# A change to a kernel

A Trainium2 kernel in Tile. Each change is traced through the code before it is run; then its result is given, and at the end why.

## The inputs

From the reference program:

~~~python
D_MODEL = 1024
BATCH = 1
SEQ = 2048
DEPTH = 1
GRID_W = 64
CTX_LEN = 256
D_MIX = D_MODEL
CONV_CH = D_MIX // 2
CONV_WIDTH = 31
N_HEADS = 8
HEAD_DIM = (D_MIX - CONV_CH) // N_HEADS
ATTN_W = N_HEADS * HEAD_DIM
NA_ROWS = 8
NA_COLS = 16
QB_W = 16
KB_W = 32
N_EXPERTS = 16
D_EXPERT = 2048
EC_FACTOR = 2
N_MOD = 6
EPS = 1e-6
NEG_INF = -1e30
W_IN_COLS = 2 * CONV_CH + 3 * ATTN_W
kernel_name = 'hybrid_conformer_natten_ec_dit'
_drawn_inputs = setup_inputs
def setup_inputs(seed: int = 0) -> dict:
    key = jax.random.key(seed)
    ks = jax.random.split(key, 21)
    f32 = jnp.float32
    def nrm(k, shape, scale):
        return jax.random.normal(k, shape, f32) * scale
    return {
        'x': nrm(ks[0], (BATCH, SEQ, D_MODEL), 1.0),
        'c': nrm(ks[1], (BATCH, D_MODEL), 1.0),
        'ctx': nrm(ks[2], (BATCH, CTX_LEN, D_MODEL), 1.0),
        'c_ctx': nrm(ks[3], (D_MODEL,), 1.0),
        'w_mod': nrm(ks[4], (DEPTH, D_MODEL, N_MOD * D_MODEL), 0.5 * D_MODEL ** -0.5),
        'b_mod': nrm(ks[5], (DEPTH, N_MOD * D_MODEL), 0.02),
        'norm_mix_g': 1.0 + nrm(ks[6], (DEPTH, D_MODEL), 0.02),
        'w_in': nrm(ks[7], (DEPTH, D_MODEL, W_IN_COLS), D_MODEL ** -0.5),
        'conv_w': nrm(ks[8], (DEPTH, CONV_WIDTH, CONV_CH), CONV_WIDTH ** -0.5),
        'conv_b': nrm(ks[9], (DEPTH, CONV_CH), 0.02),
        'conv_ln_g': 1.0 + nrm(ks[10], (DEPTH, CONV_CH), 0.02),
        'conv_ln_b': nrm(ks[11], (DEPTH, CONV_CH), 0.02),
        'rpb': nrm(ks[12], (DEPTH, N_HEADS, 2 * NA_ROWS - 1, 2 * NA_COLS - 1), 0.1),
        'w_out': nrm(ks[13], (DEPTH, D_MIX, D_MODEL), D_MIX ** -0.5),
        'norm_ffn_g': 1.0 + nrm(ks[14], (DEPTH, D_MODEL), 0.02),
        'w_router': nrm(ks[15], (DEPTH, D_MODEL, N_EXPERTS), D_MODEL ** -0.5),
        'w_gate': nrm(ks[16], (DEPTH, N_EXPERTS, D_MODEL, D_EXPERT), D_MODEL ** -0.5),
        'w_up': nrm(ks[17], (DEPTH, N_EXPERTS, D_MODEL, D_EXPERT), D_MODEL ** -0.5),
        'w_down': nrm(ks[18], (DEPTH, N_EXPERTS, D_EXPERT, D_MODEL), D_EXPERT ** -0.5),
        'norm_final_g': 1.0 + nrm(ks[19], (D_MODEL,), 0.02),
    }
def setup_inputs(seed=0):
    import zlib
    import numpy as np
    out = dict(_drawn_inputs(seed))
    spreads = {}
    factors = {'ctx': 2.991,
     'b_mod': 4.056,
     'norm_mix_g': 8.0,
     'conv_b': 8.0,
     'conv_ln_g': 8.0,
     'conv_ln_b': 8.0,
     'rpb': 8.0,
     'norm_ffn_g': 8.0,
     'norm_final_g': 2.84}
    for name, (base, spread) in spreads.items():
        noise = np.random.default_rng([zlib.crc32(name.encode()), seed]).standard_normal(out[name].shape)
        drawn = base * np.exp(spread * noise) if base else spread * noise
        out[name] = jnp.asarray(drawn.astype(out[name].dtype))
    for name, factor in factors.items():
        out[name] = (out[name] * factor).astype(out[name].dtype)
    return out
~~~

## The kernel

This version passes the check below. Parts that the changes do not touch are left out, as marked.

~~~python
from contextlib import ExitStack
import numpy as np
import concourse.bass as bass
import concourse.bacc as bacc
import concourse.tile as tile
from concourse import mybir
from concourse.masks import make_identity
F32 = mybir.dt.float32
F32R = mybir.dt.float32r
BF16 = mybir.dt.bfloat16
F16 = mybir.dt.float16
I32 = mybir.dt.int32
AF = mybir.ActivationFunctionType
OP = mybir.AluOpType
AX = mybir.AxisListType
PSUM = bass.MemoryType.PSUM
P = 128
D = 1024
KT = D // P
T = 2048
NT = T // P
L = 256
TG = 512
NG = T // TG
CONV = 512
CW = 31
# ... lines 27 to 29 left out
ROWS = T // GW
E = 16
NE = E
F = 2048
CAP = 256
EPS = 1e-6
NEG = -1e30
RG = [(0, 3, "t"), (1, 4, "m"), (3, 4, "m"), (5, 3, "b")]
BAND0 = [0, 8, 24, 32]
BTYPE = [0, 1, 1, 2]
CY = 1.32
CTX0 = ("q", 0)
ALL = {mybir.EngineType.DVE, mybir.EngineType.PE, mybir.EngineType.Activation, mybir.EngineType.Pool, mybir.EngineType.SP}
MAIN = {mybir.EngineType.DVE, mybir.EngineType.PE, mybir.EngineType.Activation}
REG = 3
PIN = (2,)
ENG = {mybir.EngineType.Pool}
LAT = 0.8
LEAD = 0.0
# ... lines 49 to 52 left out
IN_ORDER = [(a[0], int(a[1])) for a in
            "g0 a0 q0 q1 g1 a1 q2 q3 k0 g2 a2 k1 k2 g3 a3 k3 v0 v1 v2 v3".split()]
COL0 = {"a": 0, "g": CONV, "q": 2 * CONV, "k": 2 * CONV + 512, "v": 2 * CONV + 1024}
def _bias_tables():
    c0 = np.clip(np.arange(GW) - 8, 0, GW - 16)
    r0 = np.clip(np.arange(ROWS) - 4, 0, ROWS - 8)
    rows, oks = [], []
    for g in (0, 1, 3):
        t0, nt, _ = RG[g]
        for n in (0, 1, 3):
            qr = 8 * g + np.arange(8)[:, None, None, None]
            qc = 16 * n + np.arange(16)[None, :, None, None]
            kr = 4 * t0 + np.arange(4 * nt)[None, None, :, None]
# ... lines 66 to 70 left out
            rows.append(i)
            oks.append(ok.reshape(P, -1))
    return rows, oks
def host_layout(x, c, ctx, c_ctx, w_mod, b_mod, norm_mix_g, w_in, conv_w, conv_b, conv_ln_g, conv_ln_b,
                rpb, w_out, norm_ffn_g, w_router, w_gate, w_up, w_down, norm_final_g):
    A = {}
# ... lines 77 to 82 left out
    A["wm2"] = f(wm[:, :, 2:6, :].transpose(2, 0, 1, 3))
    bm = b_mod[0].reshape(6, D)
    A["bm1"] = f(bm[0:2].reshape(16, P).T)
    A["bm2"] = f(bm[2:6])
    A["ng1"] = f(norm_mix_g[0].reshape(KT, P).T)
    A["ng2"] = f(norm_ffn_g[0:1])
    A["ngf"] = f(norm_final_g[None])
    A["w_in"] = f(np.stack([w_in[0][:, COL0[s] + P * j:COL0[s] + P * (j + 1)].reshape(KT, P, P).transpose(1, 0, 2)
                            for s, j in IN_ORDER]))
    A["conv_w"] = f(conv_w[0].T.reshape(4, P, CW).transpose(1, 0, 2))
# ... lines 93 to 96 left out
    for i, o in zip(idx, ok):
        b = np.where(o[None], rp[:, i], np.float32(NEG))
        parts.append(np.concatenate([b, np.zeros((H, P, L), np.float32)], -1))
# ... lines 100 to 109 left out
class Net:
    def __init__(self, nc, tc, A):
        self.nc, self.tc, self.A = nc, tc, A
        self.S = {}
        self.fill, self.due = [], []
        self.pe = self.dve = 0.0
    def scratch(self, name, shape, dt):
        if name in self.A:
            self.S[name] = self.A[name]
        else:
            self.S[name] = self.tc.dram_tile(shape, dt, name=name)
        return self.S[name]
    def consts(self, es):
        nc, tc, A = self.nc, self.tc, self.A
# ... lines 124 to 126 left out
        self.ones = p.tile([P, P], F32, name="ones")
        nc.vector.memset(self.ones, 1.0)
        k0 = p.tile([P, 4 * CW + 4], F32, name="k0")
        self.cwt, self.nhalf = k0[:, :4 * CW].rearrange("p (j w) -> p j w", j=4), k0[:, 4 * CW:]
        nc.vector.memset(self.nhalf, -0.5)
        k1 = p.tile([P, 16], F32, name="k1")
        self.cpt, self.three = k1[:, :12].rearrange("p (j w) -> p j w", j=4), k1[:, 12:]
        nc.vector.memset(self.three, 1.5)
        self.mx = p.tile([P, 2, NT // 2], F32, name="mx")
        self.epst = p.tile([P, 2], F32, name="epst")
        nc.vector.memset(self.epst, EPS)
        for n, s, dt in (("qh", [512, T], F32), ("ql", [512, T], F32), ("kh", [512, T + L], F32),
                         ("kl", [512, T + L], F32), ("vd", [T + L, H, 192], BF16), ("cd", [4, P, T], F32),
                         ("yd", [8, P, T], F32), ("rows", [4, D], F32), ("h2d", [T, D], F32),
                         ("acc", [T, D], F32)):
            self.scratch(n, s, dt)
    def pump(self):
        while self.due or (self.fill and self.dve + 1.2 < self.pe + LEAD):
            if self.due and (self.due[0][0] <= self.dve or not self.fill):
                if self.fill and self.due[0][0] > self.pe:
                    break
                t, cost, f = self.due.pop(0)
                f()
                self.dve = max(self.dve, t) + cost
            elif self.fill and self.dve + 1.2 < self.pe + LEAD:
                try:
                    self.dve += next(self.fill[0])
                except StopIteration:
                    self.fill.pop(0)
            else:
                break
        if not self.fill:
            self.dve = max(self.dve, self.pe)
    def later(self, t, cost, f):
        self.due.append((self.pe + t, cost, f))
        self.due.sort(key=lambda e: e[0])
    def drain(self):
        for _, _, f in self.due:
            f()
        self.due = []
        for f in self.fill:
            for _ in f:
                pass
        self.fill = []
    def rstd(self, ms, t, u):
        g = self.nc.gpsimd
        n = t.shape[-1]
        g.tensor_tensor(t, ms, self.nhalf[:, :n], op=OP.pow)
# ... lines 175 to 182 left out
    def split(self, full, hi, lo, eng=None):
        nc = self.nc
        nc.scalar.copy(hi, full)
        (eng or nc.vector).tensor_sub(lo, full, hi.bitcast(F32))
    def in_proj(self):
        nc, tc, A, S = self.nc, self.tc, self.A, self.S
        with ExitStack() as es:
# ... lines 190 to 198 left out
            cwt = self.cwt
            nc.gpsimd.dma_start(cwt, A["conv_w"])
            cpt = self.cpt
            nc.gpsimd.dma_start(cpt, A["conv_p"])
            sil = self.sil = kp.tile([P, KT, 2], F32, name="sil")
            nc.scalar.activation(sil, cct, AF.Silu)
# ... lines 205 to 207 left out
            self.split(sil, s4[:, :, 0:2], s4[:, :, 2:4])
            hT = []
            pool0 = es.enter_context(tc.tile_pool(name="p0", bufs=1, reuse_waits="tile"))
            XS, SS = {}, {}
            def x_load(g):
                ctx = g == NG
                src = A["ctx"] if ctx else A["x"][g * TG:(g + 1) * TG]
                nt = 2 if ctx else 4
                xs = XS[g] = []
                if g in (1, 2):
                    t = pool.tile([P, 4, D], F32, name="xb", tag=("hhi3", "hlo3")[g - 1])
                    xs += [t[:, i] for i in range(4)]
                elif g == 3:
                    for i in range(2):
                        b = pool0.tile([P, 2, D], F32, name="xb", tag="big", bufs=2)
                        xs += [b[:, 0], b[:, 1]]
                else:
                    for i in range(nt):
                        xs.append(pool0.tile([P, D], F32, name="xs", **(dict(tag="stage", bufs=3) if i < 2 else
                                                                        dict(tag="cacc", bufs=2))))
                SS[g] = kp.tile([P, 12], F32, name="ss", bufs=3)
                for i in range(nt):
                    m = nc.sync.dma_start(xs[i], src[i * P:(i + 1) * P])
                    if ctx and i == 0:
                        self.order(m, self.xlast)
                self.xlast = m
            def x_sq(g, i):
                nc.scalar.activation(junk, XS[g][i], AF.Square, accum_out=SS[g][:, i:i + 1])
            def x_rstd(g, h):
                a, b, c = [SS[g][:, 4 * q + 2 * h:4 * q + 2 * h + 2] for q in range(3)]
                nc.vector.tensor_scalar(a, a, 1.0 / D, EPS, op0=OP.mult, op1=OP.add)
                self.rlast = self.rstd(a, b, c)
            def x_scale(g, i):
                nc.vector.tensor_scalar(XS[g][i], XS[g][i], SS[g][:, 4 + i:5 + i], None, op0=OP.mult)
# ... lines 242 to 244 left out
            def x_tr(g, k):
                nt = len(XS[g])
                tp = ss0.tile([P, nt, P], F32, name="tp", tag="tp", bufs=2)
                for i in range(nt):
                    nc.tensor.transpose(tp[:, i, :], XS[g][i][:, k * P:(k + 1) * P], self.ident)
                return tp.rearrange("p a b -> p (a b)")
            def x_hi_lo(g, k, src):
                w = 1 if g == NG else 0
                hi, lo = HB[g]
                full = pool.tile([P, src.shape[-1]], F32, name="full", tag="ev", bufs=4)
                nc.scalar.activation(full, src, AF.Identity, bias=mcol[:, w, 0, k:k + 1], scale=a1[:, w, k:k + 1])
                nc.vector.tensor_copy(hi[:, k], full)
                nc.vector.tensor_sub(lo[:, k], full, hi[:, k].bitcast(F32))
            def ctx_steps():
                x_load(NG)
                yield 0
                for i in range(2):
                    x_sq(NG, i)
                yield 0
                x_rstd(NG, 0)
                yield 0.1
                for i in range(2):
                    x_scale(NG, i)
                    yield 1.1
                HB[NG] = [pool0.tile([P, KT, L], F32R, name=n, tag="big", bufs=2) for n in ("chi", "clo")]
                for k in range(KT):
                    x_hi_lo(NG, k, x_tr(NG, k))
                    yield 0.6
                hT.append(HB[NG])
            raws, wts = {}, {}
            def dma_w(ci):
                if ci < len(IN_ORDER):
                    raws[ci] = pool0.tile([P, KT, P], F32, name="wraw", bufs=1)
# ... lines 278 to 284 stand in the diff
                hi, lo = wts[ci] = wts.get(ci) or [pool0.tile([P, KT, P], F32R, name=n, bufs=2) for n in ("whi", "wlo")]
                if IN_ORDER[ci][0] == "q":
# ... lines 287 to 298 stand in the diff
            with tc.tile_pool(name="mod1", bufs=1) as mp, tc.tile_pool(name="psm", bufs=1, space=PSUM) as pm_:
                pm = [pm_.tile([4, 512], F32, name=f"pm{n}") for n in range(4)]
                wm = {}
                def wm_load(k):
                    wm[k] = mp.tile([P, 4, 512], F32, name="wm", bufs=3)
                    for n in range(0, 4, 2):
                        nc.sync.dma_start(wm[k][:, n:n + 2].rearrange("p a b -> p (a b)"), A["wm1"][k][:, n // 2])
                XT = []
                def x0_tr(k):
                    if k % 4 == 0:
                        XT.append(pool0.tile([P, 4, TG], F32, name="xt", tag="big", bufs=2))
                    src = x_tr(0, k)
                    nc.scalar.copy(XT[-1][:, k % 4], src)
                dma_w(0)
                todo = {0: [(split_w, 0)], 1: [(x0_tr, 0), (x0_tr, 1)], 2: [(x0_tr, 2), (x0_tr, 3), (dma_w, 1)],
                        3: [(x0_tr, 4), (x0_tr, 5)], 4: [(x0_tr, 6), (x0_tr, 7)], 5: [(split_w, 1)]}
# ... lines 315 to 342 left out
                for n in range(4):
                    if n % 2:
                        nc.vector.tensor_copy(mrow[n], pm[n])
                    else:
                        nc.scalar.copy(mrow[n], pm[n])
# ... lines 348 to 351 left out
                for w in range(2):
                    nc.vector.tensor_add(mcol[:, w].rearrange("p a k -> p (a k)"), pt[:, :, 2 + w], ms[:, :, w])
                    nc.vector.scalar_tensor_tensor(a1[:, w], mcol[:, w, 1], 1.0, ng1, op0=OP.add, op1=OP.mult)
            pool = es.enter_context(tc.tile_pool(name="p1", bufs=1, reuse_waits="tile"))
            mm_ = es.enter_context(tc.tile_pool(name="ps1b", bufs=1, space=PSUM, reuse_waits="tile"))
            pp = es.enter_context(tc.tile_pool(name="ps1c", bufs=1, space=PSUM, reuse_waits="tile"))
            HB = {}
            def h_alloc(g):
                HB[g] = [pool.tile([P, KT, TG], F32R, name=f"h{n}{g}", tag=f"h{n}{g}") for n in ("hi", "lo")]
            for g in range(3):
                h_alloc(g)
            def mod2(v):
# ... lines 364 to 403 stand in the diff
                    nc.tensor.matmul(ps, w[0][:, k, :], h[1][:, k, :], start=False, stop=False)
                    nc.tensor.matmul(ps, w[1][:, k, :], h[0][:, k, :], start=False, stop=(k == KT - 1))
            vt = {}
            def vbuf(j):
                vt[j] = [pool.tile([P, 1054], F32, name="v", tag="v", bufs=3) for _ in range(2)]
            def evac_qk(s, j, n, ps, N):
                hi = pool.tile([P, N], F32R, name="ehi", tag="ev", bufs=4)
                lo = pool.tile([P, N], F32R, name="elo", tag="ev", bufs=4)
                if s == "q":
                    src = ps.rearrange("p (r n c) -> p n r c", n=4, c=16)
                    ho, lo_ = [a.rearrange("p (n r c) -> p n r c", n=4, c=16) for a in (hi, lo)]
                    nc.scalar.copy(ho, src)
                else:
                    nc.scalar.copy(hi, ps)
                def rest():
                    if s == "q":
                        nc.vector.tensor_sub(lo_, src, ho.bitcast(F32))
                    else:
                        nc.vector.tensor_sub(lo, ps, hi.bitcast(F32))
                    nc.sync.dma_start(S[s + "h"][j * P:(j + 1) * P, n * TG:n * TG + N], hi.bitcast(F32))
                    nc.sync.dma_start(S[s + "l"][j * P:(j + 1) * P, n * TG:n * TG + N], lo.bitcast(F32))
                self.later(LAT, 0.7 * N / TG, rest)
            def evac_v(j, n, ps, N):
                nt = N // P
                vf = pool.tile([P, N], F32, name="vf", tag="ev", bufs=4)
                nc.scalar.copy(vf, ps)
                tp = ss0.tile([P, nt, 2, HD], F32, name="tp", tag="tp", bufs=2)
                after.append(lambda: store_v(j, n, vf, tp, N))
            def store_v(j, n, vf, tp, N):
                nt = N // P
                for i in range(nt):
                    nc.tensor.transpose(tp[:, i].rearrange("p a b -> p (a b)"), vf[:, i * P:(i + 1) * P], self.ident)
                v3 = pool0.tile([P, nt, 2, 3, HD], BF16, name="v3", tag="stage", bufs=3)
                r = pool.tile([P, nt, 2, HD], F32, name="vr", tag="ev", bufs=4)
                nc.scalar.copy(v3[:, :, :, 0, :], tp)
                def rest1():
                    nc.vector.tensor_sub(r, tp, v3[:, :, :, 0, :])
                    nc.scalar.copy(v3[:, :, :, 1, :], r)
                def rest2():
                    nc.vector.tensor_sub(v3[:, :, :, 2, :], r, v3[:, :, :, 1, :])
                    nc.sync.dma_start(
                        S["vd"][n * TG:n * TG + N, 2 * j:2 * j + 2, :].rearrange("(t p) h e -> p t (h e)", p=P),
                        v3.rearrange("p t h a b -> p t (h a b)"))
                self.pe += 0.11 * nt
                self.later(LV1, 0.7 * N / TG, rest1)
                self.later(LV2, 0.7 * N / TG, rest2)
            def conv(j):
                v0, v1 = vt[j]
                nc.vector.memset(v0[:, :15], 0.0)
                nc.vector.memset(v1[:, 1039:], 0.0)
                nc.vector.tensor_copy(v0[:, 1039:], v1[:, 15:30])
                nc.vector.tensor_copy(v1[:, :15], v0[:, 1024:1039])
                for hf in range(2):
                    v = vt[j][hf]
                    acc = pool0.tile([P, 1024], F32, name="cacc", tag="cacc", bufs=2)
                    nc.vector.tensor_scalar(acc, v[:, :1024], cwt[:, j, 0:1], cpt[:, j, 0:1], op0=OP.mult, op1=OP.add)
                    for w in range(1, CW):
                        nc.vector.scalar_tensor_tensor(acc, v[:, w:w + 1024], cwt[:, j, w:w + 1], acc,
                                                       op0=OP.mult, op1=OP.add)
                        yield CY
                    nc.sync.dma_start(S["cd"][j, :, hf * 1024:(hf + 1) * 1024], acc)
            PE_G, PE_C = 24 * 0.216, 24 * 0.109
            side, after = [], []
            def unit(s, j, w, n, step=None):
                N = L if n == NG else TG
                ps = mm_.tile([P, N], F32, name="mm", tag="mm", bufs=4)
                mms(ps, w, hT[n])
                self.pe += PE_C if n == NG else PE_G
                if step is not None:
                    self.dve += next(step, 0) or 0
                todo = after[:]
                after.clear()
                if s in "ga":
                    dst = vt[j][n // 2][:, 15 + (n % 2) * TG:15 + (n % 2) * TG + TG]
                    if s == "g":
                        nc.scalar.activation(dst, ps, AF.Sigmoid)
                    else:
                        def rest():
                            nc.vector.tensor_mul(dst, ps, dst)
                            if n == NG - 1:
                                start(j)
                        self.later(0.2, 0.7, rest)
                elif s in "qk":
# ... lines 487 to 494 left out
            def start(j):
                self.fill.append(conv(j))
                if j < 3:
                    side.append(mod2(j))
# ... lines 499 to 515 left out
            for n in range(NG):
                ps = [mm_.tile([P, TG], F32, name="mm", tag="mm", bufs=4) for _ in range(2)]
                self.pe += 2 * PE_G
                lead = (8, 2, 4, 2)[n]
                nxt = (0, 2, 4, 2, 0)[n + 1]
                steps = ({2: s2[:1], 4: s2[1:3], 5: s2[3:4], 6: s2[4:6]}, {k: s2[6 + k:7 + k] for k in range(4)},
                         {0: s3[:2], 1: s3[2:4], 2: s3[4:6], 3: s3[6:7], 4: s3[7:8], 5: s3[8:]}, {})[n]
                for q in range(2 if n == NG - 1 else 1):
                    for k in range(KT):
# ... lines 525 to 528 left out
                                f(*a)
                        for z in range(2):
                            if n < NG - 1 or z == q:
                                mm3(ps[z], wts[z], HB[n], k)
                        if q == 0 and n and nxt and k >= KT - nxt:
# ... lines 534 to 541 stand in the diff
                if n == 1:
                    h_alloc(3)
                dst = vt[0][n // 2][:, 15 + (n % 2) * TG:15 + (n % 2) * TG + TG]
                nc.scalar.activation(dst, ps[0], AF.Sigmoid)
                nc.vector.tensor_mul(dst, ps[1], dst)
                hT.append(HB[n])
            start(0)
            region.close()
            self.dve = self.pe
            ctx = None
            last = len(IN_ORDER) - 1
            for ci, (s, j) in enumerate(IN_ORDER):
                if ci < 2 or ci == last - 1:
# ... lines 555 to 559 left out
                if ci == last:
                    for q, n in ((-1, NG), (-1, 0), (-1, 1), (0, NG), (0, 0), (0, 1), (-1, 2), (0, 2), (-1, 3), (0, 3)):
                        unit(s, j + q, wts[ci + q], n)
                        if (q, n) == (-1, NG):
                            split_w(ci)
                    break
# ... lines 566 to 573 stand in the diff
    def attention(self, outer):
        nc, tc, A, S = self.nc, self.tc, self.A, self.S
        pa = outer.enter_context(tc.tile_pool(name="p3a", bufs=1, reuse_waits="tile"))
        with ExitStack() as es:
            pool = es.enter_context(tc.tile_pool(name="p3", bufs=1, reuse_waits="tile"))
            ps = es.enter_context(tc.tile_pool(name="ps3", bufs=1, space=PSUM, reuse_waits="tile"))
            boff, o = {}, 0
            for gt, nt in (("t", 3), ("m", 4), ("b", 3)):
                for bt in range(3):
                    boff[gt, bt] = o
                    o += nt * P + L
            HB = {}
            segs = [(boff[gt, 0], 3 * (nt * P + L)) for gt, nt in (("t", 3), ("m", 4), ("b", 3))]
# ... lines 587 to 589 left out
            def load_head(h):
# ... lines 591 to 593 left out
                kh = hp.tile([P, T + L], F32R, name=f"kh{p}", tag=f"kh{p}")
                kl = hp.tile([P, T + L], F32R, name=f"kl{p}", tag=f"kl{p}")
                qs = hp.tile([P, T], F32R, name=f"qs{p}", tag=f"qs{p}")
# ... lines 597 to 601 left out
                qk[h] = [(t[s * HD:(s + 1) * HD], S[n][r]) for s in range(2)
# ... lines 603 to 607 left out
            def load_v(h):
                vb = HB[h][4]
                v = S["vd"]
                eng = nc.sync if h else nc.gpsimd
                eng.dma_start(vb[:, 32:34, :], v[T:].rearrange("(t p) h e -> p t h e", p=P)[:, :, h, :])
                for b in range(4):
                    for rr in range(4):
                        src = v[:T].rearrange("(t r c) h e -> r c t h e", r=4, c=GW)
# ... lines 616 to 620 left out
            def negate(h, s):
                n = segs[s // 3][1] // 3
                b = HB[h][3][s // 3][:, (s % 3) * n:(s % 3 + 1) * n]
                nc.vector.tensor_scalar(b, b, -1.0, None, op0=OP.mult)
            units = [(h, g, n) for h in range(H) for g in range(4) for n in range(4)]
            st, op, ot = {}, {}, {}
            def scores(u):
                h, g, n = u
                qs, kh, kl, bi, vb = HB[h]
                t0, nt, gt = RG[g]
                lo = 512 - nt * P
                sp = ps.tile([P, 768], F32, name="sp", bufs=1)
                lhs = qs[:, (4 * g + n) * P:(4 * g + n + 1) * P]
                for i, k in enumerate((kh, kl)):
                    kk = k[:, :T].rearrange("p (r c) -> p r c", c=GW)[:, 4 * t0:4 * (t0 + nt), BAND0[n]:BAND0[n] + 32]
                    nc.tensor.matmul(sp[:, lo:512], lhs, kk, start=(i == 0), stop=(i == 1))
                for i, k in enumerate((kh, kl)):
                    nc.tensor.matmul(sp[:, 512:], lhs, k[:, T:], start=(i == 0), stop=(i == 1))
                pt = pool.tile([P, 768], F32, name="pt", bufs=3)[:, lo:]
# ... lines 640 to 644 left out
                nc.vector.tensor_tensor_reduce(pt, sp[:, lo:], bi[:, b0:b0 + nt * P + L], op0=OP.add, op1=OP.min,
                                               scale=1.0, scalar=3e38, accum_out=mx)
                st[u] = (pt, mx, rs, nt + 2)
            sm = {}
            def expo(u):
                pt, mx, rs, m = st[u]
                nc.scalar.activation(pt, pt, AF.Exp, bias=mx, scale=-1.0, accum_out=rs)
            def trans(u):
# ... lines 653 to 658 left out
                nc.scalar.activation(ph[:, :m], tp[:, :m], AF.Copy, scale=PSC)
                st[u] = (ph, pl, m, tp)
            def low(u):
                ph, pl, m, tp = st[u]
                nc.vector.scalar_tensor_tensor(pl[:, :m].rearrange("p a b -> p (a b)"),
                                               tp[:, :m].rearrange("p a b -> p (a b)"), PSC,
                                               ph[:, :m].rearrange("p a b -> p (a b)"), op0=OP.mult, op1=OP.subtract)
            def pv(u):
                h, g, n = u
                ph, pl, m, _ = st.pop(u)
                vb = HB[h][4]
                t0, nt, _ = RG[g]
# ... lines 671 to 674 left out
                for i in range(m):
                    j = 8 * n + t0 + i if i < nt else 32 + i - nt
# ... lines 677 to 684 left out
                nc.scalar.copy(os_, o)
# ... lines 686 to 690 left out
            def out_pair(j, g):
# ... lines 692 to 694 left out
                nc.scalar.activation(self.yT[:, j, g * TG:(g + 1) * TG].rearrange("p (r n c) -> p r n c", n=4, c=16),
                                     tp.rearrange("p n (r c) -> p r n c", r=8), AF.Copy, scale=1.0 / PSC)
# ... lines 697 to 708 left out
            stage = []
            def early(i):
# ... lines 711 to 714 left out
                if i == 0:
                    stage.append(pa.tile([P, D], F32, name="wor0", tag="bi00"))
# ... lines 717 to 723 left out
                if 0 <= m < len(order):
                    hi, lo = self.wo[order[m]]
                    c = slice(q * 512, q * 512 + 512)
                    raw = stage[m % 2]
# ... lines 728 to 757 left out
    def out_proj(self):
        nc, tc, A, S = self.nc, self.tc, self.A, self.S
        with ExitStack() as es:
            pool = es.enter_context(tc.tile_pool(name="p4", bufs=1, reuse_waits="tile"))
            ps = es.enter_context(tc.tile_pool(name="ps4", bufs=1, space=PSUM, reuse_waits="tile"))
            W2 = 2 * P
            wo = self.wo
            for k in (1, 2, 3):
                w = pool.tile([P, 2, D], F32R, name=f"wo{k}")
                raw = pool.tile([P, D], F32, name="wor", tag="h2", bufs=2)
# ... lines 768 to 787 left out
            cpt = self.cpt
            LN, YF, Y = {}, {}, {}
# ... lines 790 to 825 left out
            def ysplit(t):
                hi = pool.tile([P, 8, P], F32R, name="yhi", bufs=2)
                lo = pool.tile([P, 8, P], F32R, name="ylo", bufs=2)
# ... lines 829 to 831 left out
            def tile_mm(t):
                xt = pool.tile([P, D], F32, name="xt", bufs=3)
                nc.sync.dma_start(xt, A["x"][t * P:(t + 1) * P])
                hi, lo = Y.pop(t)
# ... lines 836 to 855 left out
            def norm2(t):
                xt, h2, sm, _ = XT[t]
# ... lines 858 to 860 left out
            def store_h2(t):
                xt, h2, sm, _ = XT.pop(t)
# ... lines 863 to 865 left out
            R, SM, XT = {}, {}, {}
            def tail(t):
                xt, _, _, sm = XT[t]
# ... lines 869 to 879 left out
                if t % 2:
                    pr = ps.tile([2 * E, W2], F32, name="pr")
# ... lines 882 to 921 left out
        self.slot = p.tile([P, NT, E], F32, name="slot")
        self.vals = p.tile([P, NT, E, 5], BF16, name="vals")
        self.iob = p.tile([P, CAP], BF16, name="iob")
    def route_consts(self):
# ... lines 926 to 931 left out
        with tc.tile_pool(name="rtmp", bufs=1, reuse_waits="tile") as tp:
# ... lines 933 to 966 left out
    def route(self):
        nc, tc, A, S = self.nc, self.tc, self.A, self.S
        with ExitStack() as es:
            pool = es.enter_context(tc.tile_pool(name="p5", bufs=1, reuse_waits="tile"))
            ps = es.enter_context(tc.tile_pool(name="ps5", bufs=1, space=PSUM, reuse_waits="tile"))
# ... lines 972 to 1022 left out
    def moe(self):
        nc, tc, A, S = self.nc, self.tc, self.A, self.S
        with ExitStack() as es:
            pool = es.enter_context(tc.tile_pool(name="p6", bufs=1, reuse_waits="tile"))
            ps = es.enter_context(tc.tile_pool(name="ps6", bufs=1, space=PSUM, reuse_waits="tile"))
# ... lines 1028 to 1039 left out
                w = pool.tile([P, 2, 1024], F32, name="raw", tag="raw", bufs=3)
# ... lines 1041 to 1073 left out
            def gather(e, part):
# ... lines 1075 to 1082 left out
                hi = xt[:, 4 * a:4 * a + 4, i * P:(i + 1) * P]
# ... lines 1084 to 1088 left out
            W = {}
            def load(i):
# ... lines 1091 to 1093 left out
                raw = pool.tile([P, 2, 1024], F32, name="raw", tag="raw", bufs=3)
                src = A["w_gu"][e, f].rearrange("p a k c -> p a (k c)") if s == "gu" else A["w_dn"][e, f]
                nc.sync.dma_start(raw, src)
                hi = pool.tile([P, 2, 1024], F32R, name="whi6", bufs=3)
                lo = pool.tile([P, 2, 1024], F32R, name="wlo6", bufs=3)
# ... lines 1099 to 1102 left out
            def gate_up(i):
                s, e, f = chunks[i]
                hi, lo = [a.rearrange("p a (k c) -> p a k c", k=KT) for a in W.pop(i)]
                xt = X[e]
                pg = []
                for a in range(2):
                    p_ = ps.tile([P, 512], F32, name="pgu", tag="mm", bufs=7)
                    for k in range(KT):
                        nc.tensor.matmul(p_, hi[:, a, k], xt[:, k, :], start=(k == 0), stop=False)
                        nc.tensor.matmul(p_[:, :CAP], lo[:, a, k], xt[:, k, :CAP], start=False, stop=(k == KT - 1))
                    pg.append(p_)
                t = pool.tile([P, 2, CAP], F32, name="gt6", bufs=2)
                for a in range(2):
                    nc.scalar.copy(t[:, a], pg[a][:, CAP:])
# ... lines 1117 to 1125 left out
            def down(i):
                s, e, f2 = chunks[i]
                hi, lo = W.pop(i)
                if f2 == 0:
                    py[e] = [[ps.tile([P, 512], F32, name=f"py{a}{b}", tag="mm", bufs=7) for b in range(2)] for a in range(2)]
# ... lines 1131 to 1134 left out
                for ff, a in fa:
# ... lines 1136 to 1138 left out
                    for b in range(2):
                        sb = slice(b * 512, (b + 1) * 512)
                        nc.tensor.matmul(py[e][a][b], hh[:, sa], hi[:, ff, sb], start=(f == 0), stop=False)
                        nc.tensor.matmul(py[e][a][b], hh[:, sa], lo[:, ff, sb], start=False, stop=False)
                    for b in range(2):
                        sb = slice(b * 512, (b + 1) * 512)
                        nc.tensor.matmul(py[e][a][b], hl[:, sa], hi[:, ff, sb], start=False, stop=(f == 15))
            def norm(x, o, sm):
                nc.scalar.activation(o, x, AF.Square, accum_out=sm[:, 0:1])
                nc.vector.tensor_scalar(sm[:, 0:1], sm[:, 0:1], 1.0 / D, EPS, op0=OP.mult, op1=OP.add)
                self.rstd(sm[:, 0:1], sm[:, 1:2], sm[:, 2:3])
                nc.vector.scalar_tensor_tensor(o, x, sm[:, 1:2], gf, op0=OP.mult, op1=OP.mult)
            def final(t):
                x = pool.tile([P, 2, D], F32, name="xf", tag="raw", bufs=3)
                nc.sync.dma_start(x, S["acc"][2 * t * P:2 * (t + 1) * P].rearrange("(a p) d -> p a d", p=P))
                for a in range(2):
                    o = pool.tile([P, D], F32, name="of", bufs=2)
                    norm(x[:, a], o, pool.tile([P, 3], F32, name="sm7", bufs=4))
                    nc.gpsimd.dma_start(A["out"][(2 * t + a) * P:(2 * t + a + 1) * P], o)
            def rows_of(e):
                idx = AXW[e][0]
                ga = pool.tile([P, 2, D], F32, name="ga", bufs=1)
                for a in range(2):
                    nc.gpsimd.indirect_dma_start(
                        out=ga[:, a], out_offset=None, in_=S["acc"][:, :],
                        in_offset=bass.IndirectOffsetOnAxis(ap=idx[:, a:a + 1], axis=0))
                return ga
            def finish_late(e, ga):
                idx, wt = AXW[e]
                for a in range(2):
                    y = pool.tile([P, D], F32, name="y6", tag="y6", bufs=2)
                    for b in range(2):
                        sb = slice(b * 512, (b + 1) * 512)
                        nc.vector.scalar_tensor_tensor(y[:, sb], py[e][a][b], wt[:, a:a + 1], g2[:, sb],
                                                       op0=OP.mult, op1=OP.mult)
                        nc.vector.tensor_add(y[:, sb], y[:, sb], ga[:, a, sb])
                    if e < NE - 1:
                        nc.gpsimd.indirect_dma_start(
                            out=S["acc"][:, :], out_offset=bass.IndirectOffsetOnAxis(ap=idx[:, a:a + 1], axis=0),
                            in_=y, in_offset=None)
                    o = pool.tile([P, D], F32, name="of", bufs=2)
# ... lines 1180 to 1183 left out
            def finish(e):
                idx, wt = AXW[e]
                for a in range(2):
                    y = pool.tile([P, D], F32, name="y6", tag="y6", bufs=2)
                    for b in range(2):
                        sb = slice(b * 512, (b + 1) * 512)
                        nc.vector.scalar_tensor_tensor(y[:, sb], py[e][a][b], wt[:, a:a + 1], g2[:, sb],
                                                       op0=OP.mult, op1=OP.mult)
                    nc.gpsimd.indirect_dma_start(
                        out=S["acc"][:, :], out_offset=bass.IndirectOffsetOnAxis(ap=idx[:, a:a + 1], axis=0),
                        in_=y, in_offset=None, compute_op=OP.add)
# ... lines 1195 to 1232 left out
    def run(self):
        with ExitStack() as es:
# ... lines 1235 to 1237 left out
            with ExitStack() as e2:
                self.yT = e2.enter_context(self.tc.tile_pool(name="yt", bufs=1, reuse_waits="tile")).tile(
                    [P, 4, T], F32, name="yT")
                self.attention(e2)
                self.route_consts()
                self.out_proj()
            self.route()
            self.moe()
def kernel(**inputs):
    from concourse.bass_utils import run_bass_kernel_spmd
    nc = bacc.Bacc("TRN2", target_bir_lowering=False, num_devices=1)
    arrays = host_layout(**{k: np.asarray(v) for k, v in inputs.items()})
    A = {k: nc.dram_tensor(k, a.shape, mybir.dt.from_np(a.dtype), kind="ExternalInput").ap()
         for k, a in arrays.items()}
    A["out"] = nc.dram_tensor("out", (T, D), F32, kind="ExternalOutput").ap()
    with tile.TileContext(nc) as tc:
        Net(nc, tc, A).run()
    r = run_bass_kernel_spmd(nc, [arrays], core_ids=[0])
    return np.asarray(r.results[0]["out"]).reshape(1, T, D)
~~~

## The check

Each version is built for the chip and then run in the instruction-level simulator with its race detector on. The run must end, and the outputs must be finite and agree with the reference within bounds. A version can fail by a data race, a semaphore race, a deadlock, NaN or inf, wrong values, a read of memory that it has not written, or a refusal by the build. The simulator fills memory that was never written with NaN and refuses most reads of bytes that still belong to an earlier tile. Tile gives a tile its slot at its first write; tiles of one tag take their slots in the order in which the code first writes them, while other ready work may be reordered; a deadlock over slots is found when the kernel is built.

## Change 1, to the kernel above

~~~diff
--- before.py
+++ after.py
@@ -278,7 +278,7 @@
                     if ci == 0:
                         wts[0] = [pool0.tile([P, KT, P], F32R, name=n, bufs=2) for n in ("whi", "wlo")]
                     nc.sync.dma_start(raws[ci], A["w_in"][ci])
-            def split_w(ci):
+            def split_w(ci, nxt=False):
                 if ci >= len(IN_ORDER):
                     return
                 raw = raws.pop(ci)
@@ -287,12 +287,23 @@
                     self.dve += 1.25
                     nc.scalar.activation(hi, raw, AF.Copy, scale=-HD ** -0.5)
                     nc.vector.scalar_tensor_tensor(lo, raw, -HD ** -0.5, hi.bitcast(F32), op0=OP.mult, op1=OP.subtract)
+                    if nxt:
+                        dma_w(ci + 1)
                     return
                 nc.scalar.copy(hi, raw)
-                if ci != 2:
+                if ci < 2:
                     nc.gpsimd.tensor_sub(lo, raw, hi.bitcast(F32))
+                elif ci == 2 or ci == len(IN_ORDER) - 1:
+                    nc.vector.tensor_sub(lo, raw, hi.bitcast(F32))
                 else:
-                    nc.vector.tensor_sub(lo, raw, hi.bitcast(F32))
+                    def rest():
+                        nc.vector.tensor_sub(lo, raw, hi.bitcast(F32))
+                        if nxt:
+                            dma_w(ci + 1)
+                    self.later(1.2, 1.25, rest)
+                    return
+                if nxt:
+                    dma_w(ci + 1)
             region = ExitStack()
             es.enter_context(tc.manual_schedule(engines=MAIN))
             region.enter_context(tc.manual_schedule(engines=ALL - MAIN))
@@ -364,40 +375,42 @@
                 acc = pool0.tile([P, D], F32, name="macc", tag="stage", bufs=3)
                 ws = {}
                 def load(k):
+                    if k > KT + (v == 2):
+                        return
+                    ws[k] = pool0.tile([P, D], F32, name="wm2", tag="stage", bufs=3)
                     if k < KT:
-                        ws[k] = pool0.tile([P, D], F32, name="wm2", tag="stage", bufs=3)
                         m = nc.gpsimd.dma_start(ws[k], A["wm2"][v, k])
                         if v == 0 and k == 0:
                             self.order(m, self.rlast)
+                    else:
+                        nc.gpsimd.dma_start(ws[k][:1], A["bm2"][v:v + 1, :] if k == KT else A["ng2"][0:1, :])
                 load(0)
                 yield
-                for k in range(KT):
+                for k in range(KT + 1):
                     w = ws.pop(k)
                     if k == 0:
-                        nc.scalar.activation(acc, w, AF.Copy, scale=sil[:, k, 0:1])
+                        nc.vector.tensor_scalar(acc, w, sil[:, k, 0:1], None, op0=OP.mult)
+                        self.dve += 0.75
+                    elif k < KT:
+                        nc.vector.scalar_tensor_tensor(acc, w, sil[:, k, 0:1], acc, op0=OP.mult, op1=OP.add)
+                        self.dve += 1.3
                     else:
-                        nc.scalar.activation(w, w, AF.Copy, scale=sil[:, k, 0:1])
+                        nc.gpsimd.tensor_add(acc[:1], acc[:1], w[:1])
                     load(k + 1)
-                    if k:
-                        nc.gpsimd.tensor_add(acc, acc, w)
                     yield
-                rows = []
                 for n in range(2):
-                    rows.append(pool.tile([1, 512], F32, name="brow", tag="ev", bufs=4))
-                    nc.sync.dma_start(rows[n], A["bm2"][v:v + 1, n * 512:(n + 1) * 512])
-                    yield
                     c = slice(n * 512, (n + 1) * 512)
                     pr = mm_.tile([1, 512], F32, name="mm", tag="mm", bufs=4)
-                    nc.tensor.matmul(pr, self.ones[:, :1], acc[:, c], start=True, stop=False)
-                    nc.tensor.matmul(pr, self.ones[:1, :1], rows[n], start=False, stop=True)
+                    nc.tensor.matmul(pr, self.ones[:, :1], acc[:, c], start=True, stop=True)
                     row = pool.tile([1, 512], F32, name="mrow2", tag="ev", bufs=4)
                     nc.scalar.copy(row, pr)
                     if v == 2:
-                        grow = pool.tile([1, 512], F32, name="grow", tag="ev", bufs=4)
-                        nc.sync.dma_start(grow, A["ng2"][0:1, c])
-                        nc.gpsimd.tensor_mul(row, row, grow)
-                        nc.gpsimd.tensor_add(row, row, grow)
+                        g = ws[KT + 1][:1, c]
+                        nc.gpsimd.tensor_mul(row, row, g)
+                        nc.gpsimd.tensor_add(row, row, g)
                     nc.sync.dma_start(S["rows"][v:v + 1, c], row)
+                    self.pe += 0.43
+                    yield
             def mms(ps, w, h):
                 for k in range(KT):
                     nc.tensor.matmul(ps, w[0][:, k, :], h[0][:, k, :], start=(k == 0), stop=False)
@@ -534,8 +547,7 @@
                             tr(n + 1, k - KT + nxt)
                     if n == NG - 1 and q == 0:
                         dma_w(2)
-                        split_w(2)
-                        dma_w(3)
+                        split_w(2, True)
                 if n == 0:
                     for k in range(nxt):
                         tr(1, k)
@@ -566,8 +578,7 @@
                 for n in [0, 1] + ([NG] if s in "kv" else []) + [2, 3]:
                     unit(s, j, wts[ci], n, ctx)
                     if n == SPN:
-                        split_w(ci + 1)
-                        dma_w(ci + 2)
+                        split_w(ci + 1, True)
             for f in after:
                 f()
             self.drain()
~~~

### Trace

1. The diff, hunk by hunk.
 - `split_w` gains `nxt`. For 2 < ci < 19 without "q", the low half (`tensor_sub(lo, raw, ...)`) moves from Pool into a closure queued by `self.later(1.2, 1.25, rest)`. `dma_w(ci + 1)` moves in after it. Tags: `wraw` (1 slot), `whi`/`wlo` (2 each).
 - `mod2`: scale-and-add moves from ACT and Pool to DVE. The bias and gain rows now come through tag `stage` (3 slots, [P, D] F32) instead of `ev` rows, and the K=1 bias matmul goes. The yield points change.
 - The last group of the first phase calls `split_w(2, True)`.
 - The main loop calls `split_w(ci + 1, True)` and no longer calls `dma_w(ci + 2)` itself.

2. Which weight indices take which path? `IN_ORDER` has 20 entries, so `last` is 19. Entries 0 and 1 (g0, a0) use Pool with `nxt` false. Entry 2 is q0, so it takes the q branch, finishes on DVE, and calls `dma_w(3)` at once. Entries 3, 6 and 7 are also q and immediate. Entries 4, 5 and 8 to 18 are deferred. Entry 19 is immediate through `ci == len(IN_ORDER) - 1`. `split_w(2, True)` therefore matches the removed `split_w(2)` and `dma_w(3)`.

3. Can a matmul on `wts[4]` be emitted before its deferred `lo` write? `later` records `t = self.pe + 1.2`. Each unit emits its `mms` and then adds 5.18 to `self.pe` (2.62 for the context group).
 - If `fill` is empty, `pump` takes the due entry without a time test.
 - If `fill` has a convolution, `pump` takes fill steps while `dve + 1.2 < pe`. After one full unit, dve is at least the old pe + 3.98; after a context unit, at least + 1.42. Both exceed the old pe + 1.2, and t is below the new pe, so the break on `self.due[0][0] > self.pe` does not hold the entry. Earlier due entries have smaller t and leave first.
 - So one call of `pump` in a unit after the split emits `rest`. The calls of `pump` and the value of `SPN` are in lines left out.
 - The loop visits n = 0, 1, (NG), 2, 3. For SPN of 0, 1 or 2 at least one unit of the old weights follows the split. Only SPN = 3 would put the next column's matmul first. No printed line gives that value.

4. Is `raws.pop(ci)` safe now that the load is issued inside `rest`? For ci=3, `split_w(4, True)` queues `rest`, which issues `dma_w(5)`. `split_w(5, True)` comes at ci=4, at least four units later. By step 3, `rest` has run by then. The last trip: ci=17 (v1) splits 18, and its `rest` issues `dma_w(19)`. At ci=19 the first unit is (-1, NG) with `wts[18]`, followed by `split_w(19)`, which pops `raws[19]`. At least unit n = 3 of v1 lies between for the same SPN values, and the drain is not needed. `dma_w(20)` is never requested, as `split_w(19)` has `nxt` false.

5. Could the single `wraw` slot deadlock or be overwritten early? `raw` of ci is read by ACT in `nc.scalar.copy(hi, raw)` and then by DVE in `rest`. `dma_w(ci + 1)` is written after both in the same closure, so the new load waits on reads already emitted. The `wlo` slot for ci was last read by the matmuls of ci-2, all emitted before the split. DVE waits only on earlier PE work, and PE waits on a DVE instruction emitted before it. No cycle forms.

6. `mod2`, slot order in `stage`. `load(0)` writes `ws[0]`; at k=0 DVE writes `acc`; `load(1)` takes the third slot. At k=1 DVE reads `ws[1]`, and `load(2)` needs a slot: `ws[0]`, last read at k=0, is free. The middle trip k=4 is alike: `acc`, `ws[4]`, and `ws[5]` over `ws[3]`. At k=8, `w = ws[8]` holds the bias row, and `load(9)` over `ws[7]` happens only for v=2. For v of 0 or 1, `load(9)` returns since 9 > 8. `ws[10]` is never requested.
 - For v=2, `acc` and `ws[9]` stay live over the last yields. A `v3` tile in between can still use the third slot, where `ws[8]` was last read by an emitted Pool add. The context rows in two `stage` slots could compete only if `side` advanced during `ctx_steps`. That stepping is left out, and the peak held by `mod2` at a yield (`acc` plus one) did not grow.

7. Are unwritten bytes read in those row tiles? `ws[8]` and `ws[9]` are written only at `ws[k][:1]`, full width D. The reads are `w[:1]` in the Pool add and `ws[KT + 1][:1, c]`, both within that row. For k < 8 the whole tile is loaded. `ws[KT + 1]` is not popped, so the name exists at both n. This suspicion closes.

8. Values. `acc` sums w_k times `sil[:, k, 0:1]` in fp32 over k = 0..7. Then partition 0 gains the bias row. The matmul with `self.ones[:, :1]` sums 128 partitions, so the bias enters exactly once, as the removed K=1 matmul added it. `start=True, stop=True` makes a one-instruction group that overwrites its output, as the Trainium skill's PSUM page describes for `first_mm`. The gain still gives row·g + g.

9. Operand legality. DVE takes fp32 SBUF tensors with a [P, 1] pointer scalar, which the Trainium skill's VectorE page allows; all start at partition 0, so its different-quadrant hang does not arise. Pool touches only SBUF: `acc`, `w`, `row`, `g`. `pr` in PSUM is read by `nc.scalar.copy`. The row DMAs keep F32 to F32, so there is no cast.

10. Cross-engine order in `mod2`. DVE's multiply waits for the `wm2` load on the Pool queue. That load's slot waits on a DVE read from an earlier trip. The Pool add at k=8 waits for DVE's k=7, the PE matmul waits for the Pool add, then ACT copies, then Pool multiplies. Each wait goes to work emitted earlier. `acc` is updated in place by successive DVE instructions, and Tile tracks those dependencies and emits the waits. In `ev`, `brow` and `grow` disappear and `mrow2` remains, which lowers demand on its 4 slots.

11. Does every row still get written? Formerly the second row was written on the 12th `next`. Now `next` 1 loads, 2 to 10 do k=0..8, and 11 and 12 write the rows, so the work is again complete at the 12th. Only the exhaustion moves to the 13th. Three generators cost 39 steps against 36. After `start(2)` at the end of a2, 43 units remain (k1 to v3). The stepping lines are left out, so the margin is known only if about one step occurs per unit.

12. Weighing. The riskiest new access is the matmul's read of the deferred `wlo`. It is closed by `self.later(1.2, 1.25, rest)` against a unit of at least 2.62, with dve kept within 1.2 of pe, provided SPN leaves a unit after the split. Next is the added generator step, with room to spare. No printed line shows a fault. The forecast is that the check passes.

Verdict before the run: it passes the check (chance of passing: 79 in 100).

### Result

The version deadlocked.

~~~text
DeadlockException: Deadlock detected!
Tile v_2724 (needed by I-2819, InstActivation from kernel.py::492) is waiting for a slot of tag 'v' (without tag= or offset=, a tile's tag is its name) of pool 'p1' (bufs=3); all of that tag's slots are held by v_2072, v_2073, v_2723.
Tile wraw_2961 (needed by I-2962, InstDMACopy from kernel.py::280) is waiting for a slot of tag 'wraw' (without tag= or offset=, a tile's tag is its name) of pool 'p0' (bufs=1); all of that tag's slots are held by wraw_2823.
Tile mm_2871 (needed by I-2872, InstMatmult from kernel.py::416) is waiting for a slot of tag 'mm' (without tag= or offset=, a tile's tag is its name) of pool 'ps1b' (bufs=4); all of that tag's slots are held by mm_2794, mm_2826, mm_2833, mm_2864.
If the tiles on a line above must be live at the same time, raise bufs= for their tag or give some of them another tag.
  line 1264, in kernel: with tile.TileContext(nc) as tc:
~~~

## Trying a fix

I-2819 is the `nc.scalar.activation(dst, ps, AF.Sigmoid)` of g3 at n=2, the first write of `v_2724`. Tag `v` has 3 slots. `v_2072` and `v_2073` are `vt[2]`, and the first is freed only by the last of the 30 taps of `conv(2)` with hf=0 (39.6 at `CY`). `pump` emits taps by accumulated cost. The change adds 0.75 + 7 * 1.3 = 9.85 for `mod2` and 1.25 per deferred `lo`, so taps slip behind I-2819 and, likely, behind DVE work that needs later ACT or PE output. ACT, DVE and PE keep code order: a cycle. `wraw_2961` waits behind it. A repair can put the taps that free a slot before the write that takes it. Other `g` columns share the hazard, so one guard covers all; a fourth slot would need SBUF space.

~~~diff
--- before.py
+++ after.py
@@ -474,8 +474,10 @@
                         nc.vector.scalar_tensor_tensor(acc, v[:, w:w + 1024], cwt[:, j, w:w + 1], acc,
                                                        op0=OP.mult, op1=OP.add)
+                        if w == CW - 1:
+                            halves.append((j, hf))
                         yield CY
                     nc.sync.dma_start(S["cd"][j, :, hf * 1024:(hf + 1) * 1024], acc)
             PE_G, PE_C = 24 * 0.216, 24 * 0.109
-            side, after = [], []
+            side, after, halves = [], [], []
             def unit(s, j, w, n, step=None):
                 N = L if n == NG else TG
@@ -490,4 +492,9 @@
                     dst = vt[j][n // 2][:, 15 + (n % 2) * TG:15 + (n % 2) * TG + TG]
                     if s == "g":
+                        while n % 2 == 0 and len(halves) < 2 * j + n // 2 - 2:
+                            try:
+                                self.dve += next(self.fill[0])
+                            except StopIteration:
+                                self.fill.pop(0)
                         nc.scalar.activation(dst, ps, AF.Sigmoid)
                     else:
~~~

Tile number 2j + n//2 reuses the slot of the tile three earlier, so 2j + n//2 - 2 halves must be complete; the guard emits their taps before the sigmoid. Those taps read only values already emitted, so they cannot wait on that sigmoid. `self.dve` then runs ahead, yet due entries with a time up to `self.pe` still leave. The remaining risk is another slot whose emission order rested on the old costs in lines left out, such as the context or `v` columns. Chance of passing: 77 in 100.

The patched version passed the check.

The run confirms that emitting the owed taps before the sigmoid clears the deadlock; it does not show which DVE instruction blocked first, a part that rests on left-out lines, and the patched version was not run on a chip. The patch cures the fault for the check and keeps the whole change. It gives up some of `pump`'s pacing in `g` columns. The guard also covers g1 and g2.

## Why change 1 failed

The rule, from the message and the code: a slot frees only after its tile's last use, and when no other slot of the tag can come free, that use must not sit in an engine's fixed order behind work that depends, directly or through another engine's order, on the write that waits for the slot. Before the change the taps had more room in `pump`: `mod2` scaled on ACT and added on Pool, and the non-q lows from ci 4 ran on Pool, so neither was charged to `self.dve`.

On a chip. The build stops while the instructions are being ordered, so no program exists and nothing reaches a chip.

The trace in hindsight. No step visited tag `v`. Step 10 wrote "Each wait goes to work emitted earlier", which it argued for mod2's data alone; the sigmoid's slot wait is for a convolution tap emitted later. Step 5's "No cycle forms" looked at the weights alone and missed that ACT and PE could already be stuck on another tag. Step 3 used `pump` only to show that due entries leave; it never asked how many `fill` taps remained after the new `self.dve` charges. The printed `tag="v", bufs=3`, the two tiles per `vbuf`, `CY = 1.32` and the 30-tap loop show a deadline at g3, n=2, and the added charges eat into it. Step 12 ranked `wlo` as the riskiest access, and its forecast that the check passes was false.

To carry over. When a change adds modelled or real work to an engine whose fixed order also carries a paced background loop, count that loop's steps against the first write that needs its slot, for every tag it holds. A step emitted after that write is harmless if neither it nor anything ahead of it in its engine's order depends on the write; otherwise it closes a cycle when the slot cannot free before that step and no other slot of the tag can come free.
